# A change to a kernel

A Trainium2 kernel in raw Bass. Each change is traced through the code before it is run; then its result is given, and at the end why.

## The inputs

From the reference program:

~~~python
D_MODEL = 1024
BATCH = 1
SEQ = 256
DEPTH = 2
GRID_W = 64
CTX_LEN = 256
N_MIXERS = 2
N_ATTN_LAYERS = (DEPTH + N_MIXERS - 1) // N_MIXERS
N_RET_LAYERS = DEPTH // N_MIXERS
HEAD_DIM = 64
N_HEADS = D_MODEL // HEAD_DIM
N_KV_HEADS = N_HEADS // 4
GQA_GROUP = N_HEADS // N_KV_HEADS
WINDOW = 128
ATTN_BLOCK = 128
ATTN_PROJ = (N_HEADS + 2 * N_KV_HEADS) * HEAD_DIM
RET_HEADS = D_MODEL // 256
RET_QK_DIM = D_MODEL // RET_HEADS
RET_V_DIM = 2 * D_MODEL // RET_HEADS
RET_VWIDTH = 2 * D_MODEL
RET_CHUNK = 128
RET_PROJ = 2 * D_MODEL + 2 * RET_VWIDTH
D_FF = -(-8 * D_MODEL // (3 * 256)) * 256
ROPE_BASE = 10000.0
EPS = 1e-6
NEG_INF = -1e30
CHUNK = 64
WIN_CHUNKS = WINDOW // CHUNK
BAND = (WIN_CHUNKS + 1) * CHUNK
ATTN_WIDTH = D_MODEL // 2
N_Q_HEADS = ATTN_WIDTH // HEAD_DIM
N_KV_HEADS_2 = N_Q_HEADS // 4
KV_WIDTH = N_KV_HEADS_2 * HEAD_DIM
LRU_WIDTH = D_MODEL
LRU_BLOCKS = 16
LRU_BLOCK = LRU_WIDTH // LRU_BLOCKS
CONV_WIDTH = 4
LRU_C = 8.0
N_MEM = 256
def setup_inputs(seed=0):
    out = dict(first_inputs(seed))
    for name, value in second_inputs(seed + 1).items():
        if name != "x":
            out[name + "_2"] = value
    return out
def setup_inputs(seed=0):
    import zlib
    import numpy as np
    out = dict(_drawn_inputs(seed))
    spreads = {}
    factors = {'norm1_g': 6.348,
     'norm2_g': 5.336,
     'attn_q_norm': 8.0,
     'attn_k_norm': 8.0,
     'attn_sink': 8.0,
     'ret_gn_g': 8.0,
     'gate_bias_2': 3.754,
     'attn_sinks_2': 200.0,
     'lru_ba_2': 64.0,
     'lru_bx_2': 200.0,
     'mem_norm_2': 8.0,
     'ffn1_norm_2': 8.0,
     'w_attn_out_2': 12.498,
     'conv_w_2': 7.709,
     'conv_b_2': 64.0,
     'lru_wa_2': 8.0,
     'lru_wx_2': 24.435,
     'lru_lambda_2': 8.0,
     'ffn2_norm_2': 8.0,
     'w_lru_out_2': 2.852}
    for name, (base, spread) in spreads.items():
        noise = np.random.default_rng([zlib.crc32(name.encode()), seed]).standard_normal(out[name].shape)
        drawn = base * np.exp(spread * noise) if base else spread * noise
        out[name] = jnp.asarray(drawn.astype(out[name].dtype))
    for name, factor in factors.items():
        out[name] = (out[name] * factor).astype(out[name].dtype)
    return out
~~~

## The kernel

This version passes the check below. Parts that the changes do not touch are left out, as marked.

~~~python
from contextlib import ExitStack
import numpy as np
import concourse.bass as bass
from concourse import mybir
F32 = mybir.dt.float32
F32R = mybir.dt.float32r
ALU = mybir.AluOpType
ACT = mybir.ActivationFunctionType
P = 128
D = 1024
DC = D // P
S = 256
FF = 2816
FC = FF // P
COLS = 256
KCH = 4
SLOTS = 4
LAG = 3
EPS = 1e-6
MASKED = -1e30
HEADS, HD, GROUP = 16, 64, 4
RH, RQ, RV = 4, 256, 512
WH = 8
# ... lines 24 to 28 left out
    tok = np.arange(S)
# ... lines 30 to 32 left out
        half = axis // 2
# ... lines 34 to 45 left out
    alibi = np.where((back >= 0) & (back <= 2), np.abs(q - k), -MASKED)
# ... lines 47 to 50 left out
        "slopes": np.tile(-(2.0 ** -np.arange(1.0, WH + 1)) * HD ** 0.5, (P, 1)),
# ... lines 52 to 66 left out
    def __init__(self, unit_chunks, ends, iters, acts_from=0):
        self.unit_chunks = unit_chunks
        self.ends = ends
        self.iters = iters
        self.body = len(unit_chunks)
# ... lines 72 to 80 left out
    def done(self, l=None):
        return self.taken(l, self.iters - 1, self.per - 1)
# ... lines 83 to 119 left out
X_START, X_MEM = 8, 12
# ... lines 121 to 133 left out
        name, it, p = side_unit(k)
# ... lines 135 to 147 left out
GATE_B, CONV_W, FFN1_N, MIX_N, CONV_B, BA, BX, LAM, MEM_N, FFN2_N, CUR = 0, 24, 56, 64, 72, 80, 88, 96, 104, 112, 120
PRM_DMAS = 2 * 10 + 3 + 4 + 3
NORM2, FINAL_N, GN_G, Q_N, K_N, PRM3 = 0, 16, 24, 40, 41, 42
def build(nc, a, out, const_at):
    J = JOBS
    st = ExitStack()
    with st:
        def sb(name, shape, dt=F32, on=st):
            return on.enter_context(nc.sbuf_tensor(name, shape, dt))
        def sem(name):
            return st.enter_context(nc.semaphore(name))
# ... lines 159 to 164 left out
        rows = sb("rows", [P, 2 * D])
        prm = sb("prm", [P, 4, P])
# ... lines 167 to 169 left out
        ident = sb("ident", [P, P])
        ones = sb("ones", [P, P])
        alibi = sb("alibi", [P, 2 * S])
        nomask = sb("nomask", [P, S])
        sel = sb("sel", [P, 2])
        slopes = sb("slopes", [P, WH])
        c_parts = sb("c_parts", [P, DC, 4], F32R)
        c_act = sb("c_act", [P, 16])
        std = sb("std", [P, S])
        rstd = sb("rstd", [P, S])
        act_buf = sb("act_buf", [P, 2, 2 * S])
        eps = sb("eps", [P, 1])
# ... lines 182 to 195 left out
        gstd = sb("gstd", [P, 2])
        def arena(*parts):
# ... lines 198 to 206 stand in the diff
            ("sd_b", [P, 2, 2 * S], F32), ("rot_b", [P, 2, 2, S], F32),
            ("headsum", [P, 10, 20], F32), ("headback", [P, 10, P], F32), ("partner", [P, P], F32), ("cos_a", [P, S], F32), ("sin_a", [P, S], F32))
        probs = arena(("p_skip", [P, 10 * 2 * S + 4 * 256 + 4 * 2 * S + 8 * S], F32), ("probs", [P, 4, 2 * S], F32))[1]
        r_q, r_k, r_v, r_g, cos_r, sin_r, swp, rot, r_d, r_p = arena(
            ("r_q", [P, DC, S], F32), ("r_k", [P, DC, 2 * S], F32), ("r_v", [P, 4, 2 * D], F32), ("r_g", [P, 16, S], F32),
# ... lines 212 to 225 left out
        nf_m = rows[:, 0:2 * D].rearrange("p (c t) -> p c t", t=S)
        z_hi = h_hi[:].rearrange("p c (u t) -> p (c u) t", u=2)
        z_lo = h_lo[:].rearrange("p c (u t) -> p (c u) t", u=2)
        acc = st.enter_context(nc.psum_tensor("acc", [P, 2, 2, 512], F32))
        wk = st.enter_context(nc.psum_tensor("wk", [P, 4, 512], F32))
# ... lines 231 to 237 left out
        acc_free = sem("acc_free")
        x_done = sem("x_done")
        in_x, in_c, in_m = sem("in_x"), sem("in_c"), sem("in_m")
        in_prm0, in_prm, in_const = sem("in_prm0"), sem("in_prm"), sem("in_const")
        in_attn, in_tabs, in_rope = sem("in_attn"), sem("in_tabs"), sem("in_rope")
        setup = sem("setup")
        prm_t, prm_ok = sem("prm_t"), sem("prm_ok")
# ... lines 245 to 247 left out
        ada_sum, mod_ok, gain_ok = sem("ada_sum"), sem("mod_ok"), sem("gain_ok")
        sq_ok = sem("sq_ok")
        ss_ok = sem("ss_ok")
        std_ok, rstd_ok = sem("std_ok"), sem("rstd_ok")
        nf_ok, nh_ok, h_ok = sem("nf_ok"), sem("nh_ok"), sem("h_ok")
# ... lines 253 to 257 left out
        hid_hi_ok, hid_ok = sem("hid_hi_ok"), sem("hid_ok")
# ... lines 259 to 266 left out
        sum2_ok, mg_ok, mgh_ok, mg_done = [sem(k) for k in ("sum2_ok", "mg_ok", "mgh_ok", "mg_done")]
        clear_ok, soft_ok, pad_ok, z_part = [sem(k) for k in ("clear_ok", "soft_ok", "pad_ok", "z_part")]
        fin_t, fin_ok, stored = sem("fin_t"), sem("fin_ok"), sem("stored")
        def const(name):
            o, n = const_at[name]
            return a["shape_constants"][:, o:o + n]
# ... lines 273 to 290 left out
        def groups_window():
            gs = []
            for h in range(WH):
                half = slice(64 * (h % 2), 64 * (h % 2) + 64)
                gs.append(dict(
                    q=[q_2[half, h // 2, r * P:(r + 1) * P] for r in range(2)], k=k_d[half, h // 4, :], nk=S,
                    mask=[bias2[:, h % 2, r * S:(r + 1) * S] for r in range(2)], bias=True, sink=sink_l[:, h:h + 1],
                    scale=HD ** -0.5, v=[v_2[:, t, 64 * (h // 4):64 * (h // 4) + 64] for t in range(2)],
# ... lines 299 to 301 left out
        def groups_memory():
            gs = []
            for h in range(MH):
                gs.append(dict(
                    q=[cq_2[:, h, r * P:(r + 1) * P] for r in range(2)], k=km[:, h, :], nk=S, mask=[nomask[:, :]] * 2,
                    sink=None, scale=P ** -0.5, v=[vm[:, t, P * h:P * h + P] for t in range(2)],
# ... lines 308 to 313 stand in the diff
            return ITEMS0 + l * (ITEMS_WIN + ITEMS_MEM), PAIRS0 + l * (PAIRS_WIN + PAIRS_MEM)
# ... lines 315 to 321 left out
        def _(sp):
            def stream(name, src, l=None):
                job = J[name]
                def one(it):
                    for p in range(job.body):
# ... lines 327 to 329 left out
                        dst = slot[:, 0:s.shape[1], :] if s.shape[2] == COLS else \
# ... lines 331 to 337 left out
            def plain(w, k_chunks, col0=0, n=None):
                per = -(-k_chunks // KCH)
                n = n or w.shape[-1]
                def src(l, it, p):
# ... lines 342 to 350 left out
                return src
            def gate_up(gate, up):
                def src(l, it, p):
                    b, u = divmod(p, 2)
# ... lines 355 to 360 stand in the diff
            sp.dma_start(prm_rows[112:128, 0, :], a["norm1_g"].rearrange("l (r f) -> (l r) f", f=P)).then_inc(in_prm0, 16)
            stream("ada0a", plain(a["ada_w"][0], DC, 0, 2 * D))
            wqkv = a["attn_w_qkv"][0]
            stream("q0", plain(wqkv, DC, 0, D))
            stream("kv0", plain(wqkv, DC, D, 512))
            stream("ada0b", plain(a["ada_w"][0], DC, 2 * D, 4 * D))
# ... lines 367 to 403 left out
            for r in range(2):
                sp.wait_ge(fin_ok, 2 * (r + 1))
                sp.dma_start(out[0, r * P:(r + 1) * P, :], rows[:, r * D:(r + 1) * D]).then_inc(stored, 16)
            sp.wait_ge(stored, 32)
        @block.gpsimd
        def _(pool):
# ... lines 410 to 419 stand in the diff
                                ("lru_ba_2", 8), ("lru_bx_2", 8), ("lru_lambda_2", 8), ("mem_norm_2", 8), ("ffn2_norm_2", 8)):
                    src = a[name][l].rearrange("w (r f) -> (w r) f", f=P) if name == "conv_w_2" else \
                        a[name][l].rearrange("(r f) -> r f", f=P)
                    pool.dma_start(prm_rows[at:at + n, 1 + l, :], src).then_inc(in_prm, 16)
                    at += n
            pool.dma_start(prm_rows[NORM2:NORM2 + 16, 3, :], a["norm2_g"].rearrange("l (r f) -> (l r) f", f=P)).then_inc(in_prm, 16)
            pool.dma_start(prm_rows[FINAL_N:FINAL_N + 8, 3, :], a["final_norm_2"].rearrange("(r f) -> r f", f=P)).then_inc(in_prm, 16)
            pool.dma_start(prm_rows[GN_G:GN_G + 16, 3, :], a["ret_gn_g"].rearrange("l (r f) -> (l r) f", f=P)).then_inc(in_prm, 16)
            for name, at in (("attn_q_norm", Q_N), ("attn_k_norm", K_N)):
                for half in range(2):
                    pool.dma_start(prm_rows[at:at + 1, 3, half * HD:(half + 1) * HD], a[name]).then_inc(in_prm, 16)
# ... lines 431 to 439 left out
            for n, name in enumerate(("ahead", "behind", "since")):
                pool.dma_start(rows[:, n * 512:(n + 1) * 512], const(name)).then_inc(in_tabs, 16)
            pool.wait_ge(acc_free, J["dn0"].done())
            for name, t in (("cos_r", cos_r), ("sin_r", sin_r)):
                pool.dma_start(t[:].rearrange("p c t -> p (c t)"), const(name)).then_inc(in_rope, 16)
            pool.wait_ge(d_ok, RH)
            tokens(rows, a["mem_2"], in_m)
            with pool.Fori(0, LAYERS2) as l:
                pool.wait_ge(acc_free, J["kvlru"].done(l))
                pool.tensor_tensor(GI[:], GI[:], XC[:], ALU.mult).then_inc(gx_ok, 1)
                for h in range(WH):
# ... lines 451 to 457 stand in the diff
                pool.tensor_tensor(XC[:], XR[:, :, 0:S], gy[:], ALU.mult).then_inc(lru_ok, 1)
# ... lines 459 to 461 left out
        def _(pe):
# ... lines 463 to 466 left out
            def product(name, l=None, hi=h_hi, lo=h_lo, tok=slice(0, S), rows_of=None, needs=None):
                job = J[name]
                per = job.body // job.per
                def one(it):
                    for p in range(job.body):
                        b, u = divmod(p, per)
                        if u == 0:
                            slot_free(job, l, it, b)
                        if needs and needs(u):
                            pe.wait_ge(*needs(u))
                        unit_ready(job, l, it, p)
                        nk, s, last = job.unit_chunks[p], p % SLOTS, u == per - 1
                        tokens_major = rows_of if not callable(rows_of) else rows_of(b)
                        if tokens_major:
                            for n, r in enumerate(tokens_major):
                                packed = len(tokens_major) > 2
                                o = acc[:, b % 2, n // 2, (n % 2) * S:(n % 2) * S + S] if packed else acc[:, b % 2, n, 0:S]
                                for k in range(nk):
                                    x = slice(r * P, (r + 1) * P)
                                    kk = u * KCH + k
                                    for i, (xs, ws) in enumerate(((hi, w_hi), (hi, w_lo), (lo, w_hi))):
                                        mm = pe.matmul(o, xs[:, kk, x], ws[:, s, k, :],
                                                       start=(u == 0 and k == 0 and i == 0 and not (packed and n % 2)),
                                                       stop=(last and k == nk - 1 and i == 2), skip_group_check=packed)
                        else:
                            t = tok if not callable(tok) else tok(b)
                            for cb in range(2):
                                o = acc[:, b % 2, cb, 0:t.stop - t.start]
                                for k in range(nk):
                                    kk = u * KCH + k
                                    c = slice(cb * P, (cb + 1) * P)
                                    for i, (ws, xs) in enumerate(((w_hi, hi), (w_hi, lo), (w_lo, hi))):
                                        mm = pe.matmul(o, ws[:, s, k, c], xs[:, kk, t],
                                                       start=(u == 0 and k == 0 and i == 0),
                                                       stop=(last and k == nk - 1 and i == 2))
                        mm.then_inc(units_used, 1)
                if job.iters == 1:
                    one(0)
                else:
                    with pe.Fori(0, job.iters) as it:
                        one(it)
            def modulation_unit(name, it, p):
                job = J[name]
                b, u = divmod(p, 2)
                if u == 0:
                    slot_free(job, None, it, b)
                unit_ready(job, None, it, p)
                for k in range(KCH):
                    for i, ws in enumerate((w_hi, w_lo)):
                        mm = pe.matmul(acc[0:4, b % 2, 0, 0:S], c_parts[:, u * KCH + k, :], ws[:, p % SLOTS, k, :],
                                       start=(u == 0 and k == 0 and i == 0), stop=(u == 1 and k == KCH - 1 and i == 1))
                mm.then_inc(units_used, 1)
            def turn_chunk(name, c, dst):
                job = J[name]
                b = (c - (16 if name == "ada0b" else 0)) // 2
                pe.wait_ge(acc_free, job.taken(None, b // job.per, b % job.per))
# ... lines 523 to 536 stand in the diff
                            mm = pe.transpose(dst[:, c, r * P:(r + 1) * P], src[:, f:f + P], ident[:, :])
                    mm.then_inc(turned, 1)
            def attention(which, groups, l=None, beside=None, turns={}):
# ... lines 540 to 542 left out
                for i in attn_steps(groups):
                    if i < len(items):
                        g, r = items[i]
                        G = groups[g]
# ... lines 547 to 550 left out
                    if 0 <= j < len(items):
                        g, r = items[j]
                        G = groups[g]
# ... lines 554 to 556 left out
                        for t in range(G["nk"] // P):
                            mm = pe.transpose(pt_ps[j % 2][:, t * P:(t + 1) * P], G["probs"][:, j % 4, t * P:(t + 1) * P], ident[:, :])
                        for n, (name, c) in enumerate(turns.get(j, [])):
                            mm = turn_chunk(name, c, pt_ps[j % 2][:, S + 2 * n:S + 2 * n + 2])
                        mm.then_inc(t_ok, 1)
                    g = group_at(i, O_LAG, groups)
                    if g is not None:
                        G = groups[g]
                        tiles = G["nk"] // P
# ... lines 566 to 568 left out
                        for t in range(tiles):
                            mm = pe.matmul(G["out"], G["v"][t], G["probs_t"][:, g % 2, t, :], start=(t == 0),
                                           stop=(t == tiles - 1), skip_group_check=True)
                        mm.then_inc(o_ok, 1)
                    if beside:
                        beside(i)
            def beside_first(i):
# ... lines 576 to 601 stand in the diff
            pe.wait_ge(in_attn, 96)
            for c in range(10):
                pe.wait_ge(hsq, c + 1)
                pe.matmul(wk[0:20, 0, :], headsum[:, c, :], sq_b[:, c % 2, :], start=(c == 0), stop=(c == 9)).then_inc(hss, 1)
# ... lines 606 to 621 left out
            pe.wait_ge(acc_free, J["kv0"].done())
            attention("first", groups_first(), None, beside_first, SIDE_TURNS)
            product("wo0", tok=both, needs=lambda u: (o_done, PAIRS0))
# ... lines 625 to 631 stand in the diff
            product("rk", tok=both, needs=lambda u: (h_ok, 8 * 6))
            product("rv", rows_of=range(4))
            product("rg")
            def scores(h):
                pe.wait_ge(rope_ok, 8)
                for kt in range(4):
                    if h and kt % 2 == 0:
                        pe.wait_ge(rp_ok, 2 * (h - 1) + kt // 2 + 1)
                    for d in range(2):
                        mm = pe.matmul(wk[:, kt // 2, (kt % 2) * S:(kt % 2) * S + S], r_k[:, 2 * h + d, kt * P:(kt + 1) * P],
# ... lines 642 to 654 left out
            def turn_y(h):
# ... lines 656 to 659 left out
                for r in range(2):
                    pe.wait_ge(y_ok, 2 * h + r + 1)
                    for c in range(4):
                        o = acc[:, 0, c // 2, (c % 2) * S + r * P:(c % 2) * S + (r + 1) * P]
                        mm = pe.transpose(o, r_y[:, r, c * P:(c + 1) * P], ident[:, :])
                mm.then_inc(yt_ok, 1)
# ... lines 666 to 669 left out
                values(h)
            turn_y(RH - 1)
# ... lines 672 to 680 stand in the diff
                n0 = NORMS1 + l * 4
# ... lines 682 to 688 stand in the diff
                product("xr", l, needs=lambda u: (h_ok, 8 * (NORMS1 + 2) + 4 * u + 4 + l * 32))
                product("yr", l)
                product("gates", l)
# ... lines 692 to 694 left out
                for p in range(2):
                    unit_ready(job, l, 0, p)
                    for cb in range(2):
                        for k in range(KCH):
                            for i, (ws, xs) in enumerate(((w_hi, h_hi), (w_hi, h_lo), (w_lo, h_hi))):
                                mm = pe.matmul(acc[:, cb, 0, 0:S], ws[:, p, k, cb * P:(cb + 1) * P], xs[:, p * KCH + k, 0:S],
# ... lines 701 to 703 left out
                for p in range(2, 4):
                    unit_ready(job, l, 0, p)
                    wh, wl = [w[:, p].rearrange("p k n -> p (k n)") for w in (w_hi, w_lo)]
                    for c in range(DC):
# ... lines 708 to 711 left out
                        for i, (w, x) in enumerate(((wh, h_hi), (wh, h_lo), (wl, h_hi))):
                            mm = pe.matmul(o, w[:, c * P:(c + 1) * P], x[:, c, mem], start=(i == 0), stop=(i == 2))
# ... lines 714 to 716 left out
                pe.wait_ge(acc_free, J["cq"].done(l))
                for r in range(2):
                    mm = pe.transpose(wk[:, 3, r * P:(r + 1) * P], v_T[:, r * P:(r + 1) * P], ident[:, :])
                mm.then_inc(vt_ok, 1)
                pe.wait_ge(v2_ok, 1 + l)
                attention("second", groups_window() + groups_memory(), l)
                _, pair0 = attn_base("second", l)
                product("attn_out", l, needs=lambda u: (o_done, pair0 + PAIRS_WIN + PAIRS_MEM))
# ... lines 725 to 734 stand in the diff
                for c in range(DC):
                    g = 2 * r + c // 4
                    mm = pe.transpose(wk[:, g, (c % 4) * P:(c % 4 + 1) * P] if g < 3 else acc[:, 0, 0, (c % 4) * P:(c % 4 + 1) * P],
                                      nf[:, c, r * P:(r + 1) * P], ident[:, :])
                    if c % 4 == 3:
                        mm.then_inc(fin_t, 1)
        @block.scalar
        def _(act):
# ... lines 743 to 747 left out
            def split_diag(job, l, p):
                act.wait_ge(load[p], job.loaded(l, 0, p))
                act.wait_ge(zero_ok, 1 + (p - 2) + l * 2)
                src = raw[:, p, 0:2, :].rearrange("p k n -> p (k n)").rearrange("p (c j) -> p c j", j=64)
# ... lines 752 to 769 left out
            def head(name, l=None, prev=None, prev_evac=None):
                for p in range(LAG):
                    step(name, None, l, 0, p)
                    if prev:
                        evacuate(prev, prev_evac, l, J[prev].iters - 1, J[prev].body + p - LAG)
            def rest(name, evac, l=None, table=None):
                job = J[name]
                if table:
                    act.preload_act_table(table)
                for p in range(LAG, job.body):
                    step(name, evac, l, 0, p)
                    evacuate(name, evac, l, 0, p - LAG)
                if job.iters > 1:
                    with act.Fori(1, job.iters) as it:
                        for p in range(job.body):
                            step(name, evac, l, it, p)
                            if p < LAG:
                                evacuate(name, evac, l, it - 1, job.body + p - LAG)
                            else:
                                evacuate(name, evac, l, it, p - LAG)
            def tail(prev, evac, l=None):
                for p in range(LAG):
                    evacuate(prev, evac, l, J[prev].iters - 1, J[prev].body + p - LAG)
            def squares(n, half, x_from):
# ... lines 794 to 804 stand in the diff
            def deviations(n, half, shift=None, split_out=True, layer=0):
# ... lines 806 to 812 stand in the diff
                        if shift is not None:
                            act.activation(h_hi[:, c, t], src[:, c, :], ACT.Identity, bias=mod[:, layer, shift * 8 + c, half:half + 1])\
                                .then_inc(nh_ok, 1)
                        else:
                            act.copy(h_hi[:, c, t], src[:, c, :]).then_inc(nh_ok, 1)
            def attention(which, groups, l=None, beside=None, turns={}):
# ... lines 819 to 822 left out
                for i in attn_steps(groups):
                    if beside:
                        beside(i)
                    if i < len(items):
                        g, r = items[i]
                        G = groups[g]
# ... lines 829 to 837 left out
                    if 0 <= j < len(items):
                        g, r = items[j]
                        G = groups[g]
# ... lines 841 to 919 left out
            def kvlru(l, it, b):
# ... lines 921 to 927 left out
                else:
                    dst, bias = (R, BA) if b < 4 else (GI, BX)
                    for c in range(4):
                        cc = 4 * (b % 2) + c
                        ins = act.activation(dst[:, cc, :], acc[:, b % 2, c // 2, (c % 2) * S:(c % 2) * S + S], ACT.Sigmoid,
                                             bias=cur[:, bias + cc:bias + cc + 1])
# ... lines 934 to 938 left out
            def mem_out(l, it, b):
# ... lines 940 to 958 stand in the diff
            act.preload_act_table(ACT.Sqrt)
# ... lines 960 to 965 left out
            act.activation(sd_b[0:20, 0, :], wk[0:20, 0, :], ACT.Sqrt, bias=eps[0:20, 0:1], scale=1.0 / HD).then_inc(hstd, 1)
# ... lines 967 to 973 left out
            attention("first", groups_first(), None, beside_first, SIDE_TURNS)
# ... lines 975 to 988 stand in the diff
            head("rv", None, "rk", rope(4, True))
# ... lines 990 to 993 left out
            def decays(h):
                act.wait_ge(dx_in, h + 1)
                act.activation(r_d[:, 0:2, :], r_d[:, 0:2, :], ACT.Exp).then_inc(dx_e, 1)
                act.activation(r_d[:, 2:4, :], since, ACT.Exp, scale=decay[:, 0, h:h + 1]).then_inc(dc_e, 1)
                if h:
                    act.wait_ge(z_done, h)
                act.activation(act_buf[:, 0, :].rearrange("p (m n) -> p m n", m=2), since, ACT.Exp,
                               scale=decay[:, 1, 4 + h:5 + h], bias=decay[:, 2, 4 + h:5 + h]).then_inc(dc_e, 1)
# ... lines 1002 to 1075 left out
        def _(dve):
# ... lines 1077 to 1100 left out
            def evacuate(name, evac, l, it, e):
                for b in ending(J[name], e):
                    if evac:
                        block_done(J[name], l, it, b)
                        evac(l, it, b)
            def head(name, l=None, prev=None, prev_evac=None):
                for p in range(LAG):
# ... lines 1108 to 1118 stand in the diff
                            step(name, l, it, p)
                            if p < LAG:
                                evacuate(name, evac, l, it - 1, job.body + p - LAG)
                            else:
                                evacuate(name, evac, l, it, p - LAG)
            def tail(prev, evac, l=None):
                for p in range(LAG):
# ... lines 1126 to 1132 stand in the diff
                def normed(c):
                    dve.scalar_tensor_tensor(nf_n[:, c, :], xT[:, c, t], gain_of(c), rstd[:], ALU.mult, ALU.mult).then_inc(nf_ok, 1)
                def low(c):
                    dve.wait_ge(nh_ok, n * 8 + c + 1)
                    if shift is not None:
                        dve.scalar_tensor_tensor(h_lo[:, c, t], nf_n[:, c, :], mod[:, layer, shift * 8 + c, half:half + 1], h_hi[:, c, t],
                                                 ALU.add, ALU.subtract).then_inc(h_ok, 1)
                    else:
                        dve.tensor_tensor(h_lo[:, c, t], nf_n[:, c, :], h_hi[:, c, t], ALU.subtract).then_inc(h_ok, 1)
                for c in range(DC):
                    normed(c)
                    if c and split_out:
                        low(c - 1)
                if split_out:
                    low(DC - 1)
            def attention(which, groups, l=None, beside=None):
# ... lines 1149 to 1151 left out
                for i in attn_steps(groups):
                    if i < len(items):
                        g, r = items[i]
                        G = groups[g]
# ... lines 1156 to 1171 left out
                    if 0 <= j < len(items):
                        g, r = items[j]
                        G = groups[g]
# ... lines 1175 to 1183 left out
                    if g is not None and groups[g]["last"]:
                        G = groups[g]
                        dve.wait_ge(o_hi_ok, pair0 + G["pair"] + 1)
                        dve.tensor_tensor(G["lo"], G["acc"], G["hi"], ALU.subtract).then_inc(o_done, 1)
# ... lines 1188 to 1233 left out
            def branch(i):
                job = J[("attn_out", "lru_out", "mem_out")[i]]
                def evac(l, it, b):
# ... lines 1237 to 1239 left out
                    if i:
# ... lines 1241 to 1244 left out
                        if i == 2:
                            dve.wait_ge(mgh_ok, 1 + b + l * 4)
                            dve.tensor_tensor(h_lo[:, 2 * b:2 * b + 2, S:2 * S], bb(0), h_hi[:, 2 * b:2 * b + 2, S:2 * S],
                                              ALU.subtract).then_inc(mg_done, 1)
                return evac
            def modulations(n, layer, src, c0, c1):
                dve.tensor_tensor(mod[:, layer, c0:c1, :], src, prm[:, 0, 48 * layer + c0:48 * layer + c1].unsqueeze(2)
                                  .broadcast_to((P, c1 - c0, 2)), ALU.add).then_inc(mod_ok, 1)
                dve.wait_ge(mod_ok, n)
                for k, norm_g in ((0, prm[:, 0, NORM1 + 8 * layer:NORM1 + 8 * layer + 8]), (1, prm[:, 3, NORM2 + 8 * layer:NORM2 + 8 * layer + 8])):
                    if c0 <= 8 + 24 * k < c1:
# ... lines 1256 to 1261 stand in the diff
            dve.memset(nomask[:], 0.0).then_inc(setup, 1)
            dve.memset(smx[:], 0.0).then_inc(lo_done, SLOTS)
            dve.memset(snm[:], 0.0).then_inc(units_used, SLOTS)
# ... lines 1265 to 1289 stand in the diff
                ins.then_inc(soft_ok, 1)
                n[0] += 1
# ... lines 1292 to 1305 left out
            dve.tensor_scalar(decay[:, 2, :], soft[:, 0:8], -2.0 * S, None, ALU.mult)
# ... lines 1307 to 1319 stand in the diff
            dve.wait_ge(hstd, 1)
            dve.reciprocal(sd_b[0:20, 0, :], sd_b[0:20, 0, :]).then_inc(hrec, 1)
            part_ps = [wk[:, 3], acc[:, 0, 1]]
# ... lines 1323 to 1406 left out
            norm(6, 0, gain_at(1, 1, 0), 3, layer=1)
            rest("gu1", gate_up("gu1", S, 11))
# ... lines 1409 to 1415 stand in the diff
                dve.tensor_copy(cur[:, CUR:CUR + 16], lam_s[:, bass.ds(l, 1)].rearrange("p o w c -> p (o w c)")).then_inc(cur_ok, 1)
# ... lines 1417 to 1514 left out
~~~

## The check

Each version is built for the chip and then run in the instruction-level simulator with its race detector on. The run must end, and the outputs must be finite and agree with the reference within bounds. A version can fail by a data race, a semaphore race, a deadlock, NaN or inf, wrong values, a read of memory that it has not written, or a refusal by the build. The simulator fills memory that was never written with NaN and refuses most reads of bytes that still belong to an earlier tile.

## Change 1, to the kernel above

~~~diff
--- before.py
+++ after.py
@@ -198,9 +198,9 @@
             with ExitStack() as on:
                 return [sb(n, s, d, on) for n, s, d in parts]
         hid_hi, hid_lo = arena(("hid_hi", [P, FC, 2 * S], F32R), ("hid_lo", [P, FC, 2 * S], F32R))
-        nf, rows_c, prm_rows, _, ada_s = arena(
-            ("nf", [P, DC, S], F32), ("rows_c", [P, 2 * D], F32), ("prm_rows", [P, 4, P], F32),
-            ("ada_skip", [P, 2 * FC * 2 * S - 6 * D - 4 * D - 4 * P], F32), ("ada_s", [4, 6 * D], F32))
+        nf, nf_c, rows_c, prm_rows, _, ada_s = arena(
+            ("nf", [P, DC, S], F32), ("nf_c", [P, DC, S], F32), ("rows_c", [P, 2 * D], F32), ("prm_rows", [P, 4, P], F32),
+            ("ada_skip", [P, 2 * FC * 2 * S - 6 * D - 6 * D - 4 * P], F32), ("ada_s", [4, 6 * D], F32))
         (qk, v_tok, k_dup, probs_t, sq_b, sd_b, rot_b, headsum, headback, partner, cos_a, sin_a) = arena(
             ("qk", [P, 10, 2 * S], F32), ("v_tok", [P, 4, 256], F32), ("k_dup", [P, 4, 2 * S], F32),
             ("probs_t", [P, 2, 4, S], F32), ("sq_b", [P, 2, 2 * S], F32),
@@ -308,6 +308,10 @@
                     out=o_ps[h % 2][:, 0:S], pair=PAIRS_WIN + h, last=True, probs=probs2, probs_t=probs_t2, acc=o_ps[h % 2][:, 0:S],
                     hi=h_hi[:, 4 + h, 0:S], lo=h_lo[:, 4 + h, 0:S]))
             return gs
+        def normed_in(n, half):
+            return nf if not half else nf_c if isinstance(n, int) else nf_m
+        def norm_sums(n, half):
+            return wk[:, 2, 0:S] if half and isinstance(n, int) else wk[:, 3, 0:S]
         def attn_base(which, l):
             if which == "first":
                 return 0, 0
@@ -355,6 +359,7 @@
                     m = (gate, up)[b] if l is None else (gate, up)[b][l]
                     return chunks(m, u * KCH, KCH)[:, :, bass.ts(it, COLS)]
                 return src
+            sp.dma_start(ident[:, :], const("ident")).then_inc(in_prm0, 16)
             sp.dma_start(prm_rows[0:96, 0, :], a["ada_b"].rearrange("l (r f) -> (l r) f", f=P)).then_inc(in_prm0, 16)
             sp.dma_start(prm_rows[96:104, 0, :], a["c"].rearrange("l (r f) -> (l r) f", f=P)).then_inc(in_prm0, 16)
             sp.dma_start(prm_rows[104:112, 0, :], a["c_ctx"].rearrange("(r f) -> r f", f=P)).then_inc(in_prm0, 16)
@@ -410,10 +415,10 @@
             def tokens(dst, src, s):
                 for r in range(2):
                     pool.dma_start(dst[:, r * D:(r + 1) * D], src[0, r * P:(r + 1) * P, :]).then_inc(s, 16)
-            for name, t in (("ident", ident), ("ones", ones), ("alibi", alibi), ("sel", sel), ("slopes", slopes)):
-                pool.dma_start(t[:, :], const(name)).then_inc(in_const, 16)
             tokens(rows, a["x"], in_x)
             tokens(rows_c, a["ctx"], in_c)
+            for name, t in (("sel", sel), ("ones", ones), ("alibi", alibi), ("slopes", slopes)):
+                pool.dma_start(t[:, :], const(name)).then_inc(in_const, 16)
             for l in range(LAYERS2):
                 at = 0
                 for name, n in (("gate_bias_2", 24), ("conv_w_2", 32), ("ffn1_norm_2", 8), ("mix_norm_2", 8), ("conv_b_2", 8),
@@ -451,7 +456,7 @@
                     first, _ = attn_base("second", l)
                     if h >= 2:
                         pool.wait_ge(m_raw, first + 2 * (h - 2) + 2)
-                    pool.wait_ge(in_const, 16 * 5)
+                    pool.wait_ge(in_const, 16 * 4)
                     pool.tensor_tensor(bias2[:, h % 2, :], alibi[:, :], slopes[:, h:h + 1].broadcast_to((P, 2 * S)), ALU.mult)\
                         .then_inc(bias_ok, 1)
                 pool.wait_ge(scan_ok, 8 + l * 8)
@@ -523,14 +528,16 @@
                 return pe.matmul(dst, ada_s[0:4, c * P:(c + 1) * P], sel[0:4, :], start=True, stop=True)
             def norm(n, half):
                 pe.wait_ge(sq_ok, n + 1)
-                src = nf if not half or isinstance(n, int) else nf_m
+                src, dst = normed_in(n, half), norm_sums(n, half)
                 for c in range(DC):
-                    mm = pe.matmul(wk[:, 3, 0:S], ones[:, :], src[:, c, :], start=(c == 0), stop=(c == DC - 1))
+                    mm = pe.matmul(dst, ones[:, :], src[:, c, :], start=(c == 0), stop=(c == DC - 1))
                 mm.then_inc(ss_ok, 1)
-            def turn_in(src, s, bank0):
+            def turn_in(src, s, banks):
                 pe.wait_ge(s, 32)
                 for g in range(4):
-                    dst = (wk[:, g] if bank0 == 0 else acc[:, g // 2, g % 2]).rearrange("p (c t) -> p c t", c=2)
+                    if s is in_c:
+                        pe.wait_ge(x_done, g + 1)
+                    dst = banks[g].rearrange("p (c t) -> p c t", c=2)
                     for c in range(2):
                         for r in range(2):
                             f = r * D + (2 * g + c) * P
@@ -576,26 +583,30 @@
                 for k in range(SIDE_UNITS):
                     if side_step(k) + 2 == i:
                         modulation_unit(*side_unit(k))
-            pe.wait_ge(in_const, 16 * 5)
-            pe.wait_ge(in_prm0, 64)
-            pe.wait_ge(in_prm, 16 * PRM_DMAS)
-            pe.wait_ge(setup, 2)
-            for t, n in enumerate((P, CUR, CUR, PRM3)):
-                mm = pe.transpose(wk[:, 3, t * P:t * P + n], prm_rows[0:n, t, :], ident[0:n, 0:n])
-            mm.then_inc(prm_t, 1)
-            turn_in(rows, in_x, 1)
-            pe.wait_ge(x_done, 4)
-            turn_in(rows_c, in_c, 1)
-            pe.wait_ge(x_done, X_START)
+            pe.wait_ge(in_prm0, 16 * 5)
+            def turn_parameters(dst, tiles):
+                for t in tiles:
+                    n = (P, CUR, CUR, PRM3)[t]
+                    mm = pe.transpose(dst[:, t * P:t * P + n], prm_rows[0:n, t, :], ident[0:n, 0:n])
+                mm.then_inc(prm_t, 1)
+            turn_parameters(wk[:, 3], range(1))
             pe.wait_ge(c_lo_ok, 1)
-            with pe.Fori(0, J["ada0a"].iters) as it:
+            for p in range(J["ada0a"].body):
+                modulation_unit("ada0a", 0, p)
+            turn_in(rows, in_x, [wk[:, 0], wk[:, 1], wk[:, 2], acc[:, 0, 1]])
+            turn_in(rows_c, in_c, [wk[:, 0], wk[:, 1], wk[:, 2], acc[:, 0, 1]])
+            with pe.Fori(1, J["ada0a"].iters) as it:
                 for p in range(J["ada0a"].body):
                     modulation_unit("ada0a", it, p)
+            pe.wait_ge(in_const, 16 * 4)
+            pe.wait_ge(x_done, X_START)
             for c in range(16):
                 mm = turn_chunk("ada0a", c, wk[:, 2, 2 * c:2 * c + 2])
             mm.then_inc(ada_sum, 1)
             norm(0, 0)
             norm(1, 1)
+            pe.wait_ge(in_prm, 16 * PRM_DMAS)
+            turn_parameters(wk[:, 0], range(1, 4))
             both = slice(0, 2 * S)
             product("q0", tok=both, needs=lambda u: (h_ok, 16))
             product("kv0", tok=both, rows_of=lambda b: range(4) if b else None)
@@ -625,7 +636,7 @@
             norm(2, 0)
             norm(3, 1)
             product("gu0", tok=both, needs=lambda u: (h_ok, 8 * 4))
-            product("dn0", hi=hid_hi, lo=hid_lo, tok=both, needs=lambda u: (hid_ok, 11))
+            product("dn0", hi=hid_hi, lo=hid_lo, tok=both, needs=lambda u: (hid_ok, min(2 * u + 2, 11)))
             norm(4, 0)
             norm(5, 1)
             product("rq", needs=lambda u: (h_ok, 8 * 4 + 4 * u + 4))
@@ -672,9 +683,9 @@
             product("rwo", hi=z_hi, lo=z_lo, needs=lambda u: (z_done, RH))
             norm(6, 0)
             product("gu1", needs=lambda u: (h_ok, 8 * 6 + 4 * u + 4))
-            product("dn1", hi=hid_hi, lo=hid_lo, needs=lambda u: (hid_ok, 22))
+            product("dn1", hi=hid_hi, lo=hid_lo, needs=lambda u: (hid_ok, 11 + min(2 * u + 2, 11)))
             pe.wait_ge(acc_free, J["dn1"].done())
-            turn_in(rows, in_m, 1)
+            turn_in(rows, in_m, [acc[:, g // 2, g % 2] for g in range(4)])
             pe.wait_ge(x_done, X_MEM)
             mem = slice(S, 2 * S)
             with pe.Fori(0, LAYERS2) as l:
@@ -682,7 +693,7 @@
                 norm(n0, 0)
                 product("gua", l, needs=lambda u: (h_ok, 8 * NORMS1 + 4 * u + 4 + l * 32))
                 norm(n0 + 1, 1)
-                product("dna", l, hi=hid_hi, lo=hid_lo, needs=lambda u: (hid_ok, 33 + l * 22))
+                product("dna", l, hi=hid_hi, lo=hid_lo, needs=lambda u: (hid_ok, 22 + min(2 * u + 2, 11) + l * 22))
                 product("memk", l, tok=mem, needs=lambda u: (h_ok, 8 * (NORMS1 + 2) + l * 32))
                 norm(n0 + 2, 0)
                 product("memv", l, rows_of=range(2, 4))
@@ -725,10 +736,10 @@
                 product("lru_out", l, tok=mem, needs=lambda u: (lru_done, 1 + l))
                 product("mem_out", l, hi=h_hi[:, 4:8, :], lo=h_lo[:, 4:8, :],
                         needs=None)
-                product("w_out", l, tok=mem, needs=lambda u: (mg_done, 4 + l * 4))
+                product("w_out", l, tok=mem, needs=lambda u: (mg_done, 2 * u + 2 + l * 4))
                 norm(n0 + 3, 0)
                 product("gub", l, needs=lambda u: (h_ok, 8 * (NORMS1 + 3) + 4 * u + 4 + l * 32))
-                product("dnb", l, hi=hid_hi, lo=hid_lo, needs=lambda u: (hid_ok, 44 + l * 22))
+                product("dnb", l, hi=hid_hi, lo=hid_lo, needs=lambda u: (hid_ok, 33 + min(2 * u + 2, 11) + l * 22))
             norm(NORM_LAST, 0)
             pe.wait_ge(nf_ok, 8 * (NORM_LAST + 1))
             for r in range(2):
@@ -794,11 +805,12 @@
                 t = slice(half * S, half * S + S)
                 act.preload_act_table(ACT.Sqrt)
                 act.wait_ge(*x_from)
-                if not (isinstance(n, int) and n == 0):
+                if isinstance(n, int) and half:
+                    if n > 1:
+                        act.wait_ge(h_ok, 8 * (n - 1))
+                elif not (isinstance(n, int) and n == 0):
                     act.wait_ge(h_ok, 8 * n)
                 act.activation(normed_in(n, half)[:], xT[:, :, t], ACT.Square).then_inc(sq_ok, 1)
-            def normed_in(n, half):
-                return nf if not half or isinstance(n, int) else nf_m
             def norm(n, half, x_from, shift=None, split_out=True, layer=0):
                 squares(n, half, x_from)
                 deviations(n, half, shift, split_out, layer)
@@ -806,7 +818,9 @@
                 t = slice(half * S, half * S + S)
                 src = normed_in(n, half)
                 act.wait_ge(ss_ok, n + 1)
-                act.activation(std[:], wk[:, 3, 0:S], ACT.Sqrt, bias=eps[:, 0:1], scale=1.0 / D).then_inc(std_ok, 1)
+                if not (isinstance(n, int) and n == 0):
+                    act.wait_ge(rstd_ok, n)
+                act.activation(std[:], norm_sums(n, half), ACT.Sqrt, bias=eps[:, 0:1], scale=1.0 / D).then_inc(std_ok, 1)
                 if split_out:
                     for c in range(DC):
                         act.wait_ge(nf_ok, n * 8 + c + 1)
@@ -940,19 +954,21 @@
                 act.wait_ge(mg_ok, 1 + b + l * 4)
                 act.copy(h_hi[:, 2 * b:2 * b + 2, S:2 * S], gates[:, 2 * b:2 * b + 2, :]).then_inc(mgh_ok, 1)
             act.wait_ge(setup, 2)
-            act.wait_ge(prm_ok, 3)
+            act.wait_ge(prm_ok, 1)
             act.activation(c_act[:], prm[:, 0, C_COL:C_COL + 16], ACT.Silu).then_inc(c_ok, 1)
             act.wait_ge(c_ok, 1)
             cc = c_act[:].rearrange("p (w k) -> p k w", w=2)
             act.copy(c_parts[:].rearrange("p k (w s) -> p k w s", s=2)[:, :, :, 0], cc).then_inc(c_hi_ok, 1)
             head("ada0a")
+            rest("ada0a", None)
+            head("q0", None, "ada0a", None)
+            squares(0, 0, (x_done, X_START))
+            squares(1, 1, (x_done, X_START))
+            deviations(0, 0, 0)
+            deviations(1, 1, 0)
+            rest("q0", q0)
             act.wait_ge(soft_v, 1)
             act.activation(soft_e[:], soft_t[:], ACT.Exp).then_inc(soft_a, 1)
-            rest("ada0a", None)
-            head("q0", None, "ada0a", None)
-            norm(0, 0, (x_done, X_START), 0)
-            norm(1, 1, (x_done, X_START), 0)
-            rest("q0", q0)
             head("kv0", None, "q0", q0)
             rest("kv0", kv0)
             tail("kv0", kv0)
@@ -975,14 +991,18 @@
             head("wo0")
             rest("wo0", None)
             head("gu0", None, "wo0", None)
-            norm(2, 0, (acc_free, J["wo0"].done()), 3)
-            norm(3, 1, (acc_free, J["wo0"].done()), 3)
+            squares(2, 0, (acc_free, J["wo0"].done()))
+            squares(3, 1, (acc_free, J["wo0"].done()))
+            deviations(2, 0, 3)
+            deviations(3, 1, 3)
             rest("gu0", gate_up("gu0", 2 * S, 0), None, ACT.Silu)
             head("dn0", None, "gu0", gate_up("gu0", 2 * S, 0))
             rest("dn0", None)
             head("rq", None, "dn0", None)
-            norm(4, 0, (acc_free, J["dn0"].done()), 0, layer=1)
-            norm(5, 1, (acc_free, J["dn0"].done()), 0, layer=1)
+            squares(4, 0, (acc_free, J["dn0"].done()))
+            squares(5, 1, (acc_free, J["dn0"].done()))
+            deviations(4, 0, 0, layer=1)
+            deviations(5, 1, 0, layer=1)
             rest("rq", rope(0, False))
             head("rk", None, "rq", rope(0, False))
             rest("rk", rope(4, True))
@@ -1108,11 +1128,13 @@
                     step(name, l, 0, p)
                     if prev:
                         evacuate(prev, prev_evac, l, J[prev].iters - 1, J[prev].body + p - LAG)
-            def rest(name, evac, l=None):
+            def rest(name, evac, l=None, between=None):
                 job = J[name]
                 for p in range(LAG, job.body):
                     step(name, l, 0, p)
                     evacuate(name, evac, l, 0, p - LAG)
+                if between:
+                    between()
                 if job.iters > 1:
                     with dve.Fori(1, job.iters) as it:
                         for p in range(job.body):
@@ -1126,7 +1148,7 @@
                     evacuate(prev, evac, l, J[prev].iters - 1, J[prev].body + p - LAG)
             def norm(n, half, gain_of, shift=None, split_out=True, layer=0):
                 t = slice(half * S, half * S + S)
-                nf_n = nf if not half or isinstance(n, int) else nf_m
+                nf_n = normed_in(n, half)
                 dve.wait_ge(std_ok, n + 1)
                 dve.reciprocal(rstd[:], std[:]).then_inc(rstd_ok, 1)
                 dve.wait_ge(rstd_ok, n + 1)
@@ -1256,6 +1278,10 @@
                         dve.scalar_tensor_tensor(gain[:, layer, k], mod[:, layer, 8 + 24 * k:16 + 24 * k, :], 1.0,
                                                  norm_g.unsqueeze(2).broadcast_to((P, DC, 2)), ALU.add, ALU.mult).then_inc(gain_ok, 1)
                 dve.wait_ge(gain_ok, (1, 2, 4)[n - 1])
+            def inputs():
+                banks = [wk[:, 0], wk[:, 1], wk[:, 2], acc[:, 0, 1]]
+                turned_in(0, 0, banks)
+                turned_in(4, 1, banks)
             def gain_at(layer, k, half):
                 return lambda c: gain[:, layer, k, c, half:half + 1]
             dve.memset(eps[:], EPS).then_inc(setup, 1)
@@ -1265,25 +1291,31 @@
             dve.memset(sden[:], 0.0).then_inc(acc_free, 2)
             dve.wait_ge(prm_t, 1)
             dve.tensor_copy(prm[:, 0, :], wk[:, 3, 0:P]).then_inc(prm_ok, 1)
-            dve.tensor_copy(prm[:, 1:3, 0:CUR], wk[:, 3, P:3 * P].rearrange("p (t n) -> p t n", t=2)[:, :, 0:CUR]).then_inc(prm_ok, 1)
-            dve.tensor_copy(prm[:, 3, 0:PRM3], wk[:, 3, 3 * P:3 * P + PRM3]).then_inc(prm_ok, 1)
-            def turned_in(n0, half):
+            def turned_in(n0, half, banks):
                 for g in range(4):
                     dve.wait_ge(turned, n0 + g + 1)
                     dve.tensor_copy(xT[:, 2 * g:2 * g + 2, half * S:(half + 1) * S],
-                                    acc[:, g // 2, g % 2].rearrange("p (c t) -> p c t", c=2)).then_inc(x_done, 1)
-            turned_in(0, 0)
-            turned_in(4, 1)
+                                    banks[g].rearrange("p (c t) -> p c t", c=2)).then_inc(x_done, 1)
             dve.wait_ge(c_hi_ok, 1)
             parts = c_parts[:].rearrange("p k (w s) -> p k w s", s=2)
             dve.tensor_tensor(parts[:, :, :, 1], c_act[:].rearrange("p (w k) -> p k w", w=2), parts[:, :, :, 0], ALU.subtract)\
                 .then_inc(c_lo_ok, 1)
+            head("ada0a")
+            rest("ada0a", ada, None, inputs)
+            head("q0", None, "ada0a", ada)
+            dve.wait_ge(ada_sum, 1)
+            modulations(1, 0, wk[:, 2, 0:32].rearrange("p (c w) -> p c w", w=2), 0, 16)
+            norm(0, 0, gain_at(0, 0, 0), 0)
+            norm(1, 1, gain_at(0, 0, 1), 0)
+            dve.wait_ge(prm_t, 2)
+            dve.tensor_copy(prm[:, 1:3, 0:CUR], wk[:, 0, P:3 * P].rearrange("p (t n) -> p t n", t=2)[:, :, 0:CUR]).then_inc(prm_ok, 1)
+            dve.tensor_copy(prm[:, 3, 0:PRM3], wk[:, 0, 3 * P:3 * P + PRM3]).then_inc(prm_ok, 1)
             dve.wait_ge(prm_ok, 3)
             dve.tensor_copy(soft_in[:, 8:24].rearrange("p (l n) -> p l n", l=2), prm[:, 1:3, LAM:LAM + 8]).then_inc(soft_ok, 1)
             dve.wait_ge(in_prm, 16 * PRM_DMAS)
             dve.wait_ge(soft_ok, 1)
             dve.scalar_tensor_tensor(soft_t[:], soft_in[:], -1.0, soft_in[:], ALU.mult, ALU.min).then_inc(soft_v, 1)
-            head("ada0a")
+            rest("q0", None)
             dve.wait_ge(soft_a, 1)
             n = [1]
             def chained(ins):
@@ -1307,13 +1339,6 @@
             lam = soft[:, 8:24].rearrange("p (l n) -> p l n", l=2)
             dve.tensor_scalar(lam_s[:, :, 0, :], lam, -8.0, None, ALU.mult)
             chained(dve.tensor_scalar(lam_s[:, :, 1, :], lam, -16.0, None, ALU.mult))
-            rest("ada0a", ada)
-            head("q0", None, "ada0a", ada)
-            dve.wait_ge(ada_sum, 1)
-            modulations(1, 0, wk[:, 2, 0:32].rearrange("p (c w) -> p c w", w=2), 0, 16)
-            norm(0, 0, gain_at(0, 0, 0), 0)
-            norm(1, 1, gain_at(0, 0, 1), 0)
-            rest("q0", None)
             head("kv0", None, "q0", None)
             rest("kv0", None)
             dve.wait_ge(in_attn, 96)
@@ -1409,7 +1434,7 @@
             head("dn1", None, "gu1", gate_up("gu1", S, 11))
             rest("dn1", residual(1, 5, False, 2))
             tail("dn1", residual(1, 5, False, 2))
-            turned_in(8, 1)
+            turned_in(8, 1, [acc[:, g // 2, g % 2] for g in range(4)])
             with dve.Fori(0, LAYERS2) as l:
                 n0 = NORMS1 + l * 4
                 dve.tensor_copy(cur[:, 0:CUR], prm[:, bass.ds(l + 1, 1), 0:CUR].rearrange("p o n -> p (o n)")).then_inc(cur_ok, 1)
~~~

### Trace

1. Hunks in the diff's order.
 - Arena: `nf_c` is added, `rows_c` and `prm_rows` move up, and `ada_skip` shrinks.
 - `normed_in` and `norm_sums`: norms with `half` set and an int `n` (1, 3, 5) use `nf_c` and PSUM bank `wk[:, 2]`; the others use `wk[:, 3]`.
 - SP loads `ident` on `in_prm0`. Pool loads the token rows first, then four constants on `in_const`; its wait becomes `16 * 4`.
 - PE: `norm` takes its destination from `norm_sums`; `turn_in` takes a list of banks and waits on `x_done`; parameter turns are split in two; iteration 0 of `ada0a` comes before the token transposes.
 - `dn0`, `dn1`, `dna`, `dnb` and `w_out` get per-unit waits on `hid_ok` and `mg_done`.
 - ACT: both squares of a pair run before both deviations; `rstd_ok` guards `std`; the softplus Exp moves.
 - DVE: `rest` gets `between`; `inputs` copies x and ctx; the second and third parameter copies and the softplus chain move after the first norms.

2. Arena total. With D = 1024, X = 2·22·512 = 22528 words. New: 2D + 2D + 2D + 512 + (X − 12D − 512) + 6D = X. The skip is 9728 words, positive. `ada_s` stays at 65536..90112 bytes. No growth.

3. New overlaps. `nf_c` is at 8–16 KiB, `rows_c` at 16–24, `prm_rows` at 24–26. `qk` (0–20), `v_tok` (20–24) and `k_dup` (24–32) share these bytes. `qk` and `v_tok` are first written by the evacuations of `q0` and `kv0`, which follow `needs=lambda u: (h_ok, 16)` and, in PE order, the last parameter transposes; `k_dup` is filled from `qk` after that. For norms 4 and 5, `r_q` (0–8) is written only after an `rq` product that waits for `h_ok` 40, by when norm 4's reads of `nf` are over; `r_k` (8–24) follows `h_ok` 48, which covers `nf_c`. Closed.

4. Counts. `in_prm0` gets five DMAs, awaited at 80. `in_const` gets four, awaited at 64. `prm_t` gets one increment per call, so 1 then 2. `prm_ok` reaches 1 before the Silu and 3 before `soft_in`. `ident` is covered by `in_prm0` and `sel` by the `in_const` wait before `turn_chunk`. These agree.

5. Is there a cycle at the start? PE runs the units of iteration 0, then `turn_in`. DVE's `rest` does the steps of iteration 0 and then `inputs`, which waits for `turned` 1..8. PE's ctx transposes wait for `x_done` 1..4, which DVE gives from the x copies. The acc evacuations of iteration 0 that remain come in DVE's `Fori`, when PE needs them for iteration 1. `acc[:, 0, 1]` is a different bank from `acc[0:4, b % 2, 0]`. DVE gives `soft_v` before `rest("q0", None)`, ACT takes it after its own `rest("q0", q0)`, and `soft_a` is awaited by DVE only afterwards. No cycle in the printed lines.

6. Is `std` or `rstd` overwritten too soon? ACT's `act.wait_ge(rstd_ok, n)` puts the next `std` write after the reciprocal. On DVE, `low(7)` of norm 0 has waited for `nh_ok` 8, which ACT gives after `nf_ok` 8, so every read of `rstd` has finished before norm 1's reciprocal. Held safe by that wait.

7. Does bank `wk[:, 2]` have a free period for norm 1? PE writes it with `turn_chunk("ada0a", c, wk[:, 2, 2 * c:2 * c + 2])` for c = 0..15, so columns 0..31, then `mm.then_inc(ada_sum, 1)`. DVE waits `ada_sum` 1 and reads those columns in `modulations(1, 0, wk[:, 2, 0:32]...)`, marking `mod_ok`. PE then runs `norm(0, 0)` into `wk[:, 3]` and `norm(1, 1)` into `wk[:, 2, 0:S]`, columns 0..255 of the bank that DVE is reading.

8. What orders that PE write after the DVE read? The only wait in PE's `norm(1, 1)` is `pe.wait_ge(sq_ok, 2)`. ACT raises `sq_ok` to 2 in `squares(1, 1, (x_done, X_START))`. There `if n > 1` is false for n = 1, so the only wait printed is `x_done` 8, which DVE gives inside `inputs`, well before `modulations`. ACT issues both squares before `deviations(0, 0, 0)`, so none of the later `nf_ok` or `std_ok` handshakes lies on the path. PE's `norm(0, 0)` waits only for `sq_ok` 1.

9. Could an earlier ACT instruction carry the order? The ones in front are `rest("ada0a", None)` and `head("q0", ...)`. The body of `step` is left out, but any DVE partner of those steps is in DVE's own `rest("ada0a", ada, None, inputs)` or `head("q0", None, "ada0a", ada)`, which DVE issues before `dve.wait_ge(ada_sum, 1)`. None of them can follow the modulation read. `mod_ok` and `gain_ok` are waited for by DVE in the printed lines, not by PE. In the old code `squares(1)` waited for `h_ok` 8, which came after the read; that link was removed and the destination moved into this bank.

10. Consequence. On a slow DVE the matmul with `start=True` overwrites the modulation sums, or hits the bank during the read. The Trainium skill's PSUM page says a TensorE write and a VectorE access to one bank and quadrant must be kept apart by semaphores, since the hardware does not arbitrate. PE does spend eight fp32 matmuls of norm 0 in between, but that is time, not order.

11. Other reuse of banks. `wk[:, 3]` for norm 0 follows the `prm` copy through `prm_ok`, `c_ok`, `c_lo_ok`. `wk[:, 0]` for the late parameter turns follows `x_done` 8. `wk[:, 2]` for ada chunks follows `x_done` 8 too. All three have a semaphore path.

12. Partial waits. A gate-up block gives 256 columns, two chunks; unit u of a down product reads chunks 4u..4u+3, blocks 2u and 2u+1, hence 2u + 2, capped at 11 for the sixth unit. `w_out` has two units over four merge blocks: 2, then 4. Right.

13. Weighing. Space, counts, aliasing and start order hold. One pair has no path: DVE's read of `wk[:, 2, 0:32]` and PE's norm 1 sums into the same columns. In a usual schedule the read probably comes first, so values may be right, yet a detector that follows semaphores should report the pair. Forecast: a data race on PSUM bank `wk[:, 2]` at `norm(1, 1)`.

Verdict before the run: it fails with a data race (chance of passing: 12 in 100).

### Result

The version failed with a data race.

~~~text
PsumBankConflict: PSUM bank conflict (core 0): PE WRITE(wk) and the earlier DVE READ(wk) both use PSUM bank 6, partitions 0-31, and nothing orders them: the earlier instruction is DVE instruction #43 and engine PE is only synchronized with DVE instructions through #42.
Prior Instruction I-12637 : DVE TensorTensor wait:S[ada_sum]>=1 out=[dt.float32@mod_set:[[192, 128], [1, 32]]] in=[dt.float32@wk_set+1024:[[2048, 128], [1, 32]], dt.float32@prm_set:[[512, 128], [1, 16], [0, 2]]] op=AluOpType.add  update:S[mod_ok]++1
Current Instruction I-2099 :  PE Matmult wait:S[sq_ok]>=2 out=[dt.float32@wk_set+1024:[[2048, 128], [1, 256]]] in=[dt.float32@nf_c_set:[[2048, 128], [1, 256]], dt.float32@ones_set:[[128, 128], [1, 128]]] start_tensor_calc=True stop_tensor_calc=False tile_size=(128, 128) tile_position=(0, 0) 
~~~

## Trying a fix

Steps 7 and 8 found it: DVE #43 is the `modulations(1, 0, ...)` add reading `wk[:, 2, 0:32]`, and the PE Matmult after `sq_ok` 2 is `norm(1, 1)`. PE knows DVE only through #42; it must await #43's own signal, `mod_ok` 1.

~~~diff
--- before.py
+++ after.py
@@ -605,4 +605,5 @@
             mm.then_inc(ada_sum, 1)
             norm(0, 0)
+            pe.wait_ge(mod_ok, 1)
             norm(1, 1)
             pe.wait_ge(in_prm, 16 * PRM_DMAS)
~~~

`mod_ok` 1 completes with the DVE read, so every later PE write to `wk[:, 2]` is ordered behind it. That read needs only `ada_sum` 1 and earlier work, so no cycle arises. Later `mod_ok` increments follow DVE's own wait for the first. Norms 3 and 5 reach the bank after `acc_free` waits. The remaining risk is a second fault that this one hid, in the reordered start or among the partial waits, where several lines are left out. Chance of passing: 80 in 100.

The patched version passed the check.

The check confirms that the pair is ordered and that nothing else is flagged in the patched version, which was not run on a chip. The patch cures the fault with one wait. It gives up only norm 1's sums running beside the modulation's add; the early `squares(1, 1, ...)` and the move to `wk[:, 2]` stay. The try's "must await #43's own signal" is too strict, since a later signal that is ordered after the read would do, such as `gain_ok` 1. A wait in ACT before those squares would also order it, but would hold them back.

## Why change 1 failed

The rule is in the Trainium skill's PSUM page: a TensorE write and a VectorE read of one bank and quadrant must be kept apart by semaphores. Before the change, norm 1 wrote `wk[:, 3]`, and its squares waited for `h_ok` 8, which DVE gives after the modulation. On a chip a collision or overwritten sums could follow if DVE lags.

The trace in hindsight. Steps 7 to 10 decided it and hold: both accesses in `wk[:, 2]`, PE waiting for `sq_ok` 2 alone, and the `h_ok` link gone. Step 2's sum also holds, with a skip of 9728 words.

Step 9 rested partly on the left-out body of `step`, and argued past it from DVE's issue order; the result bears it out. The patched version adds only the one wait and passes, so for the checker the doubts closed in steps 4, 5, 11 and 12 are settled.

To carry over. When a change moves a matmul's output to another PSUM bank or drops a wait before it, list the last accesses to the same bank and quadrants by every other engine, and find for each a chain of semaphore waits that leads from its completion to the matmul. The chain may start at a later signal that is ordered after the access, and may pass through another engine.
